# A change to a kernel

A Trainium2 kernel in raw Bass. Each change is traced through the code before it is run; then its result is given, and at the end why.

## The inputs

From the reference program:

~~~python
D_MODEL = 1024
BATCH = 1
SEQ = 512
DEPTH = 2
N_MEM = 256
N_MIXERS = 2
N_GLA = (DEPTH + 1) // 2
N_CONV = DEPTH // 2
GLA_HEADS = 4
GLA_DK = 128
GLA_DV = 256
GLA_QK = GLA_HEADS * GLA_DK
GLA_V = GLA_HEADS * GLA_DV
GLA_GATE_RANK = 16
GLA_GATE_NORM = 16.0
GLA_CHUNK = 64
CONV_CH = D_MODEL
CONV_WIDTH = 31
MEM_HEADS = 4
MEM_DH = 128
MEM_W = MEM_HEADS * MEM_DH
D_FF = 2816
ALPHA = (2 * DEPTH) ** 0.25
BETA = (8 * DEPTH) ** -0.25
LN_EPS = 1e-5
RMS_EPS = 1e-6
GLA_IN = 2 * GLA_QK + 2 * GLA_V + GLA_GATE_RANK + MEM_W
GLA_OUT_IN = GLA_V + MEM_W
CONV_IN = 2 * CONV_CH + MEM_W
CONV_OUT_IN = CONV_CH + MEM_W
kernel_name = "hybrid_gla_conformer_deepnorm_memory"
_drawn_inputs = setup_inputs
def setup_inputs(seed: int = 0) -> dict:
    key = jax.random.key(seed)
    ks = jax.random.split(key, 20)
    nrm = lambda k, shape, s: jax.random.normal(k, shape, jnp.float32) * s
    return {
        "x": nrm(ks[0], (BATCH, SEQ, D_MODEL), 1.0),
        "mem": nrm(ks[1], (BATCH, N_MEM, D_MODEL), 1.0),
        "ln_g": 1.0 + nrm(ks[2], (DEPTH, 3, D_MODEL), 0.01),
        "ln_b": nrm(ks[3], (DEPTH, 3, D_MODEL), 0.01),
        "ffn1_w_gu": nrm(ks[4], (DEPTH, D_MODEL, 2 * D_FF), D_MODEL ** -0.5),
        "ffn1_w_down": nrm(ks[5], (DEPTH, D_FF, D_MODEL), BETA * D_FF ** -0.5),
        "ffn2_w_gu": nrm(ks[6], (DEPTH, D_MODEL, 2 * D_FF), D_MODEL ** -0.5),
        "ffn2_w_down": nrm(ks[7], (DEPTH, D_FF, D_MODEL), BETA * D_FF ** -0.5),
        "mem_w_kv": nrm(ks[8], (DEPTH, D_MODEL, 2 * MEM_W), D_MODEL ** -0.5),
        "gla_w_in": nrm(ks[9], (N_GLA, D_MODEL, GLA_IN), D_MODEL ** -0.5),
        "gla_w_gate2": nrm(ks[10], (N_GLA, GLA_GATE_RANK, GLA_QK), GLA_GATE_RANK ** -0.5),
        "gla_b_gate": nrm(ks[11], (N_GLA, GLA_QK), 0.01),
        "gla_g_onorm": 1.0 + nrm(ks[12], (N_GLA, GLA_DV), 0.01),
        "gla_w_out": nrm(ks[13], (N_GLA, GLA_OUT_IN, D_MODEL), BETA * GLA_OUT_IN ** -0.5),
        "conv_w_in": nrm(ks[14], (N_CONV, D_MODEL, CONV_IN), D_MODEL ** -0.5),
        "conv_w_dw": nrm(ks[15], (N_CONV, CONV_WIDTH, CONV_CH), CONV_WIDTH ** -0.5),
        "conv_b_dw": nrm(ks[16], (N_CONV, CONV_CH), 0.01),
        "conv_ln_g": 1.0 + nrm(ks[17], (N_CONV, CONV_CH), 0.01),
        "conv_ln_b": nrm(ks[18], (N_CONV, CONV_CH), 0.01),
        "conv_w_out": nrm(ks[19], (N_CONV, CONV_OUT_IN, D_MODEL), BETA * CONV_OUT_IN ** -0.5),
    }
def setup_inputs(seed=0):
    import zlib
    import numpy as np
    out = dict(_drawn_inputs(seed))
    spreads = {}
    factors = {'gla_w_gate2': 3.108,
     'gla_b_gate': 24.252,
     'gla_g_onorm': 55.629,
     'conv_b_dw': 8.0,
     'conv_ln_g': 53.668,
     'conv_ln_b': 54.165,
     'mem': 3.328,
     'mem_w_kv': 3.24}
    for name, (base, spread) in spreads.items():
        noise = np.random.default_rng([zlib.crc32(name.encode()), seed]).standard_normal(out[name].shape)
        drawn = base * np.exp(spread * noise) if base else spread * noise
        out[name] = __import__('jax').numpy.asarray(drawn.astype(out[name].dtype))
    for name, factor in factors.items():
        out[name] = (out[name] * factor).astype(out[name].dtype)
    return out
~~~

## The kernel

This version passes the check below. Parts that the changes do not touch are left out, as marked.

~~~python
from contextlib import ExitStack
import concourse.bass as bass
from concourse import mybir
ALU = mybir.AluOpType
ACT = mybir.ActivationFunctionType
F32 = mybir.dt.float32
F32R = mybir.dt.float32r
I32 = mybir.dt.int32
AX_X = mybir.AxisListType.X
P = 128
SEQ = 512
D = 1024
# ... lines 13 to 17 left out
FK = FF // P
# ... lines 19 to 47 left out
DOWN_K = [4, 4, 7, 7]
# ... lines 49 to 55 left out
LATE = 3
TAPS_K = [8, 8, 7, 7]
DIAG_PAIR = [3, 5, 7]
PE_TAPS = sum(TAPS_K)
PLAIN = 2
PER_FFN = 2 * FK - 2 * PLAIN
SUMMED = FK - 2 * PLAIN
KEPT = 6
UP_BANKS = [(2, 3), (6, 7)]
LN_FFN = [0, 2, 3, 6]
LN_GLA_OUT, LN_CONV, LN_CONV_OUT = 1, 4, 5
LN_ROW = {0: 0, 1: 1, 2: 2, 3: 3, 5: 4, 6: 5}
HALVED = [6, 4, 6, 6, DK, 4, 6]
UNIT = [0, 2, 4, 6, 8, 9, 11]
HALF = SEQ // 2
def before(counts):
    return [sum(counts[:i]) for i in range(len(counts))]
Y_BASE = before(HALVED)
# ... lines 74 to 80 stand in the diff
LAST_ROWS = [(0, 0, 0, 4), (0, 1, 0, 4), (1, 0, 0, 4), (1, 1, 0, 2), (1, 1, 2, 2)]
def half_no(ln, h, d):
    return HALF_BASE[ln] + (DK - HALVED[ln]) * h + d - HALVED[ln]
def half_even(ln, h, d):
    first = HALVED[ln]
    return EVEN_BASE[ln] + first // 2 + (DK - first) * h + (d - first) // (1 + h) + 1
def x_base(ln, h=1):
    return DK * (UNIT[ln] + h + 1)
def tokens(ln, h):
    return slice(0, SEQ) if HALVED[ln] == DK else slice(HALF * h, HALF * h + HALF)
def blocks(ln, h):
    return range(TB) if HALVED[ln] == DK else range(2 * h, 2 * h + 2)
RES_BASE = [0, 16, 32, 48, 64, 64, 80]
RES_PER = 2
def gated_by(f, i):
    return PER_FFN * f + (2 * i if isinstance(i, int) and i < PLAIN else 4 * i - 2 * PLAIN)
def summed(f, i, g):
    return SUMMED * f - 2 * PLAIN + 2 * i + g
def build(nc, a, out):
# ... lines 100 to 102 left out
    with ExitStack() as ctx:
        def sem(name):
            return ctx.enter_context(nc.semaphore(name))
        def views(*specs):
            got = []
            with ExitStack() as part:
                for n, (name, shape, dt) in enumerate(specs):
                    got.append(part.enter_context(nc.sbuf_tensor(name, shape, dt)))
# ... lines 111 to 129 left out
        whi = sb("whi", [P, 2, 8, 256], F32R)
        wlo = sb("wlo", [P, 2, 8, 256], F32R)
# ... lines 132 to 147 left out
        h_hi, h_lo = views(("h_hi", [P, FK, SEQ], F32R), ("h_lo", [P, FK, SEQ], F32R))
# ... lines 149 to 190 left out
        bank = [ctx.enter_context(nc.psum_tensor(f"bank{i}", [P, SEQ], F32)) for i in range(8)]
# ... lines 192 to 206 left out
        hi_ready, lo_ready, w_used = sem("hi_ready"), sem("lo_ready"), sem("w_used")
# ... lines 208 to 213 left out
        y_even, y_evac, res_done, u0_ready, u_acc, q_acc, sq_done = (
            sem(n) for n in ("y_even", "y_evac", "res_done", "u0_ready", "u_acc", "q_acc", "sq_done"))
# ... lines 216 to 218 left out
        y_half, u_half, sq_half, q_half = (sem(n) for n in ("y_half", "u_half", "sq_half", "q_half"))
# ... lines 220 to 251 left out
        def _(sp):
            def load(n, s, src, free=None):
                if not isinstance(n, int) or n >= 2:
                    if free is None:
                        sp.wait_ge(lo_ready, n - 1)
# ... lines 257 to 319 left out
            def diagonals(g):
                kc = TAPS_K[g]
                sp.wait_ge(w_used, DIAG_N + g - 1)
# ... lines 323 to 382 left out
            def conv_load(j, free=None):
# ... lines 384 to 386 left out
                if free is None:
                    sp.wait_ge(lo_ready, n + j - 1)
# ... lines 389 to 400 left out
            for j in range(3, 10):
                sp.wait_ge(w_used, n + j - 1)
# ... lines 403 to 423 left out
            for n, (j, b, k0, kn) in enumerate(LAST_ROWS):
# ... lines 425 to 429 left out
                sp.dma_start(to[:, 2 + b, c:c + P * kn], out_tok[:, 4 * j + k0:4 * j + k0 + kn, 2 + b, :]).then_inc(out_stored, 16)
            sp.wait_ge(out_stored, 16 * (DK + len(LAST_ROWS)))
        @block.gpsimd
        def _(pool):
# ... lines 434 to 462 left out
            def rsqrt(ln, h):
                part = slice(blocks(ln, h)[0], blocks(ln, h)[-1] + 1)
# ... lines 465 to 582 left out
        def _(act):
# ... lines 584 to 792 left out
            for n in range(8):
                act.wait_ge(w_used, n + 1)
                if n == 0:
                    act.wait_ge(raw_loaded[0], 32)
                    nc.scalar.copy(whi[:, 0, 0:4, :], raw[:, 0, 0:4, :]).then_inc(third_hi, 1)
                    nc.scalar.copy(whi[:, 0, 4:8, :], raw[:, 0, 4:8, :]).then_inc(hi_ready, 1)
# ... lines 799 to 823 left out
            def step(j, kc=8, width=256):
                act.wait_ge(w_used, GLA_N + j + 1)
# ... lines 826 to 861 left out
            for j in range(8):
                if j < 6:
                    step(4 + j)
                else:
                    act.wait_ge(w_used, GLA_N + 4 + j + 1)
# ... lines 867 to 885 left out
            def r_evac(j):
                act.wait_ge(w_used, GLA_N + 12 + j + 1)
# ... lines 888 to 920 left out
            def conv_step(j, kc=8):
                act.wait_ge(w_used, CONV_N + j + 1)
                split_hi(t0 + (j + 2) // 2, j % 2, kc)
            def gated(j):
                n, b = GLU_EVAC.index(2 * (j + 1)), 2 * (j % 2)
                act.wait_ge(w_used, CONV_N + j + 1)
# ... lines 927 to 996 left out
        def _(dve):
            def split_lo(n, s, kc=8, width=256):
                dve.wait_ge(hi_ready, n + 1)
                if not isinstance(n, int) or n:
                    dve.wait_ge(lo_ready, n)
                nc.vector.tensor_tensor(wlo[:, s, 0:kc, 0:width], raw[:, s, 0:kc, 0:width],
                                        whi[:, s, 0:kc, 0:width].bitcast(F32), ALU.subtract).then_inc(lo_ready, 1)
# ... lines 1004 to 1022 left out
            def h_lo_parts(f, ks):
                for k in ks:
                    dve.wait_ge(h_hi_done, FK * f + k + 1)
                    nc.vector.tensor_tensor(h_lo[:, k, :], hid[:, k, :], h_hi[:, k, :].bitcast(F32), ALU.subtract).then_inc(h_done, 1)
            def plain_pair(f, i):
# ... lines 1028 to 1038 left out
                for t in range(2):
                    dve.wait_ge(w_used, FFN_N[f] + 2 * i + 2)
                    dve.wait_ge(silu_done, gated_by(f, i) + t + 1)
                    nc.vector.tensor_tensor(hid[:, 2 * i + t, :], act_out[t], bank[UP_BANKS[i][t]][:, :], ALU.mult).then_inc(mul_done, 1)
                if i + 1 < PLAIN:
                    split_lo(FFN_N[f] + 2 * i + 3, 1)
            def combine(f, i, g, step):
# ... lines 1046 to 1049 left out
                if step == 0:
                    nc.vector.tensor_scalar(r6, r1, -1.0, None, ALU.mult).then_inc(part_done, 1)
# ... lines 1052 to 1057 left out
                else:
                    nc.vector.tensor_tensor(r5, r6, p5_copy[:, :], ALU.add).then_inc(part_done, 1)
            def summed_pair(f, i):
# ... lines 1061 to 1081 left out
                dve.wait_ge(w_used, n + 2)
                for m, b in enumerate((4, 7, 6, 5)):
                    tok = slice(m % 2 * HALF, m % 2 * HALF + HALF)
                    dve.wait_ge(silu_done, gated_by(f, i) + m + 1)
                    nc.vector.tensor_tensor(hid[:, bass.ds(2 * i + m // 2, 1), tok],
                                            act_out[m // 2][:, tok].rearrange("p (a s) -> p a s", a=1),
                                            bank[b][:, tok].rearrange("p (a s) -> p a s", a=1), ALU.mult).then_inc(mul_done, 1)
            def blk(x, d):
                return x[:, bass.ds(d, 1), :].rearrange("p a s -> p (a s)")
            def add_sum(ln, d):
                dve.wait_ge(y_evac, Y_BASE[ln] + d + 1)
                if isinstance(d, int) and d == 1:
                    dve.wait_ge(u0_ready, ln + 1)
                    nc.vector.tensor_tensor(usum, u[:, 0, :], u[:, 1, :], ALU.add).then_inc(u_acc, 1)
                else:
                    dve.wait_ge(u_acc, ACC_BASE[ln] + d - 1)
                    nc.vector.tensor_tensor(usum, usum, blk(u, d), ALU.add).then_inc(u_acc, 1)
            def add_square(ln, d, t):
                dve.wait_ge(sq_done, Y_BASE[ln] + d + 1)
                if isinstance(d, int) and d == 1:
                    nc.vector.tensor_tensor(qsum, sq[0], sq[1], ALU.add).then_inc(q_acc, 1)
                else:
                    dve.wait_ge(q_acc, ACC_BASE[ln] + d - 1)
                    nc.vector.tensor_tensor(qsum, qsum, sq[t], ALU.add).then_inc(q_acc, 1)
            def take_shift(ln):
                dve.wait_ge(y_evac, Y_BASE[ln] + 1)
                dve.wait_ge(shift_ready, ln + 1)
                nc.vector.tensor_tensor(u[:, 0, :], u[:, 0, :], shift, ALU.subtract).then_inc(u0_ready, 1)
            def scaled_x(ln, d):
                res = RES_BASE[ln] + RES_PER * d
                src = xlo[:, :, :].bitcast(F32)
                if d == 0:
                    nc.vector.tensor_scalar(u[:, 0, :], src[:, 0, :], ALPHA, None, ALU.mult).then_inc(res_done, 1)
                else:
                    nc.vector.scalar_tensor_tensor(out=u[:, d, :], in0=src[:, d, :], scalar=ALPHA, in1=shift,
                                                   op0=ALU.mult, op1=ALU.subtract).then_inc(res_done, 1)
                dve.wait_ge(res_done, res + 1)
                nc.vector.scalar_tensor_tensor(out=u[:, d, :], in0=xhi[:, d, :].bitcast(F32), scalar=ALPHA,
                                               in1=u[:, d, :], op0=ALU.mult, op1=ALU.add).then_inc(res_done, 1)
            def residual_pair(ln, p, n_used, coef, banks, between=None, scaled=()):
                for t in range(2):
# ... lines 1123 to 1127 left out
                    if d not in scaled:
                        scaled_x(ln, d)
                    dve.wait_ge(res_done, RES_BASE[ln] + RES_PER * (d + 1))
                    if t == 0:
                        dve.wait_ge(y_even, EVEN_BASE[ln] + p + 1)
                    else:
                        dve.wait_ge(w_used, n_used)
                    nc.vector.scalar_tensor_tensor(out=u[:, d, :], in0=bank[banks[t]][:, :], scalar=coef, in1=u[:, d, :],
                                                   op0=ALU.mult, op1=ALU.add).then_inc(y_evac, 1)
                    if d == 0:
                        take_shift(ln)
                    else:
                        add_sum(ln, d)
                add_square(ln, 2 * p + 1, 1)
            def half_block(ln, h, d, n_used, coef, banks):
                tok, no = tokens(ln, h), half_no(ln, h, d)
                dve.wait_ge(res_done, RES_BASE[ln] + RES_PER * (d + 1))
                if h == 1 and d % 2:
                    dve.wait_ge(w_used, n_used - (DK - 1 - d) // 2)
                else:
                    dve.wait_ge(y_even, half_even(ln, h, d))
                nc.vector.scalar_tensor_tensor(out=u[:, d, tok], in0=bank[banks[h][d - HALVED[ln]]][:, tok], scalar=coef,
                                               in1=u[:, d, tok], op0=ALU.mult, op1=ALU.add).then_inc(y_half, 1)
                if d == HALVED[ln]:
                    dve.wait_ge(u_acc, ACC_BASE[ln] + HALVED[ln] - 1)
                else:
                    dve.wait_ge(u_half, no)
                dve.wait_ge(y_half, no + 1)
                nc.vector.tensor_tensor(usum[:, tok], usum[:, tok], u[:, d, tok], ALU.add).then_inc(u_half, 1)
            def half_square(ln, h, d):
                tok, no = tokens(ln, h), half_no(ln, h, d)
                if d == HALVED[ln]:
                    dve.wait_ge(q_acc, ACC_BASE[ln] + HALVED[ln] - 1)
                else:
                    dve.wait_ge(q_half, no)
                dve.wait_ge(sq_half, no + 1)
                nc.vector.tensor_tensor(qsum[:, tok], qsum[:, tok], sq[d % 2][:, tok], ALU.add).then_inc(q_half, 1)
            def norm_by_halves(ln, n_used, coef, banks, n):
                if n is not None:
                    split_lo(n, 0)
                half_block(ln, 0, 6, None, coef, banks)
                half_block(ln, 0, 7, None, coef, banks)
                half_square(ln, 0, 6)
                half_square(ln, 0, 7)
                norm(ln, 0)
                half_block(ln, 1, 6, None, coef, banks)
                half_block(ln, 1, 7, n_used, coef, banks)
# ... lines 1175 to 1181 left out
            def spare_split_lo(n):
                dve.wait_ge(hi_ready, n + 1)
                dve.wait_ge(lo_ready, n)
                nc.vector.tensor_tensor(spare_lo[:, 0:DOWN_K[2], :], raw[:, 0, 0:DOWN_K[2], :],
                                        spare_hi[:, 0:DOWN_K[2], :].bitcast(F32), ALU.subtract).then_inc(lo_ready, 1)
            def residual_ffn(f, ln, n0):
                if 0 < f < 3:
                    dve.wait_ge(early_stored, 16 * (EARLY * f + 1))
                for p in range(4):
                    if p == 0:
                        split_lo(n0 + 1, 1, DOWN_K[1])
# ... lines 1193 to 1195 left out
                    else:
                        split_lo(n0 + 4 * p + 2, 0, DOWN_K[2])
                    if p == 0:
                        h_lo_parts(f, range(14, FK))
                    split_lo(n0 + 4 * p + 3, 1, DOWN_K[3])
                    if p < 3:
                        split_lo(n0 + 4 * p + 4, 0, DOWN_K[0])
# ... lines 1203 to 1228 left out
            def statistics(ln, h):
                unit, bs = UNIT[ln] + h, blocks(ln, h)
                part, c0, nb = slice(bs[0], bs[-1] + 1), 2 * bs[0], len(bs)
                dve.wait_ge(stats_mm, unit + 1)
                nc.vector.tensor_scalar(mean_sq[:, c0:c0 + 2 * nb], bank[5][:, c0:c0 + 2 * nb], 1.0 / D, None,
                                        ALU.mult).then_inc(stat_step, 1)
                dve.wait_ge(stat_step, 3 * unit + 1)
                nc.vector.tensor_tensor(sq_mean[:, part], mean_sq[:, c0:c0 + nb], mean_sq[:, c0:c0 + nb],
                                        ALU.mult).then_inc(stat_step, 1)
# ... lines 1238 to 1241 left out
                nc.vector.tensor_scalar(var[:, part], var[:, part], 0.0, LN_EPS, ALU.max, ALU.add).then_inc(var_ready, 1)
            def last_rows(ln):
# ... lines 1244 to 1246 left out
                for n in range(4):
                    j, b = divmod(n, 2)
                    dve.wait_ge(fin_rows, n + 1)
                    nc.vector.scalar_tensor_tensor(out=out_tok[:, 4 * j:4 * j + 4, 2 + b, :],
                                                   in0=bank[ROW_BANK[b][j]][:, :].rearrange("p (k e) -> p k e", k=4),
                                                   scalar=mean_sq[:, 4 + b:5 + b], in1=gain[j].rearrange("p (k e) -> p k e", k=4),
                                                   op0=ALU.subtract, op1=ALU.mult).then_inc(rows_centred, 1)
                dve.wait_ge(rs_ready, unit + 1)
                for j, b, k0, kn in LAST_ROWS[1:]:
                    rows = out_tok[:, 4 * j + k0:4 * j + k0 + kn, 2 + b, :]
                    dve.wait_ge(rows_centred, 2 * j + b + 1)
                    nc.vector.scalar_tensor_tensor(out=rows, in0=rows, scalar=rs[:, 2 + b:3 + b],
                                                   in1=offset[j].rearrange("p (k e) -> p k e", k=4)[:, k0:k0 + kn, :],
                                                   op0=ALU.mult, op1=ALU.add).then_inc(fin_dve, 1)
# ... lines 1261 to 1266 left out
            def norm(ln, h):
                unit, tok, bs = UNIT[ln] + h, tokens(ln, h), blocks(ln, h)
                part = slice(bs[0], bs[-1] + 1)
                statistics(ln, h)
                def centre(k):
                    nc.vector.scalar_tensor_tensor(out=u[:, k, tok], in0=mean_at(ln), scalar=-1.0 / D, in1=u[:, k, tok],
                                                   op0=ALU.mult, op1=ALU.add).then_inc(centred, 1)
                def scale(k):
                    dve.wait_ge(centred, DK * unit + k + 1)
                    nc.vector.tensor_tensor(u[:, k, tok], u[:, k, tok], bank[7][:, tok], ALU.mult).then_inc(normed, 1)
# ... lines 1277 to 1281 left out
                nc.vector.tensor_tensor(
                    diag_rstd[:, tok].rearrange("p (b c) -> p b c", b=n),
                    ident[:, :].rearrange("p (a c) -> p a c", a=1).to_broadcast([P, n, P]),
                    rs[:, part].rearrange("p (b a) -> p b a", a=1).to_broadcast([P, n, P]), ALU.mult).then_inc(rstd_diag, 1)
# ... lines 1286 to 1304 left out
            def maxima(m, h):
# ... lines 1306 to 1312 left out
                nc.vector.tensor_scalar(neg_max, row_max, -MEM_SCALE, None, ALU.mult).then_inc(neg_max_done, 1)
# ... lines 1314 to 1319 left out
            def normalise(m, h):
# ... lines 1321 to 1324 left out
                for b in range(TB):
                    nc.vector.tensor_scalar(probs[:, b, :], probs[:, b, :], inv_sum[:, b:b + 1], None,
                                            ALU.mult).then_inc(p_norm, 1)
# ... lines 1328 to 1350 left out
            nc.vector.tensor_tensor(wlo[:, 0, 4:8, :], raw[:, 0, 4:8, :], whi[:, 0, 4:8, :].bitcast(F32),
                                    ALU.subtract).then_inc(lo_ready, 1)
# ... lines 1353 to 1357 left out
            nc.vector.tensor_tensor(wlo[:, 1, 4:8, :], raw[:, 1, 4:8, :], whi[:, 1, 4:8, :].bitcast(F32),
                                    ALU.subtract).then_inc(lo_ready, 1)
# ... lines 1360 to 1363 left out
            nc.vector.tensor_tensor(wlo[:, 0, 4:8, :], raw[:, 0, 4:8, :], whi[:, 0, 4:8, :].bitcast(F32),
                                    ALU.subtract).then_inc(lo_ready, 1)
# ... lines 1366 to 1372 left out
            def gates():
                for h in range(HEADS):
                    dve.wait_ge(z_mm, h + 1)
                    nc.vector.tensor_scalar(bk[:, h, :], bank[Z_BANK[h]][:, :], prm[:, ROW_GATE + h:ROW_GATE + h + 1], None,
                                            ALU.add).then_inc(gate_in, 1)
                for h in range(HEADS):
# ... lines 1379 to 1383 left out
                    nc.vector.tensor_tensor_scan(bk[:, h, :], reset, gate_exp[h], 0.0, ALU.mult, ALU.add).then_inc(gate_chain, 1)
                dve.wait_ge(gate_chain, 2 * HEADS + 1)
            def decayed(h):
# ... lines 1387 to 1396 left out
                nc.vector.scalar_tensor_tensor(out=qkv[:, h, :], in0=qkv[:, h, :], scalar=GLA_SCALE, in1=exp_a,
                                               op0=ALU.mult, op1=ALU.mult).then_inc(prods, 1)
                dve.wait_ge(exps, 4 * h + 2)
                nc.vector.tensor_tensor(ke[:, h, :], qkv[:, 4 + h, :], exp_b, ALU.mult).then_inc(prods, 1)
                dve.wait_ge(exps, 4 * h + 4)
                nc.vector.tensor_tensor(qkv[:, 4 + h, :], qkv[:, 4 + h, :], exp_a, ALU.mult).then_inc(prods, 1)
            dve.wait_ge(w_used, GLA_N + 4)
# ... lines 1404 to 1430 left out
            for h in range(HEADS):
                s_h = states[:, h % 2, :, :]
                for c in range(7):
# ... lines 1434 to 1436 left out
                    add = bank[6 + c % 2][:, (c // 2 % 2) * 256:(c // 2 % 2) * 256 + 256]
                    if c == 0:
                        nc.vector.tensor_copy(s_h[:, 0, :], add).then_inc(state_done, 1)
                    else:
                        dve.wait_ge(state_done, 7 * h + c)
                        nc.vector.scalar_tensor_tensor(out=s_h[:, c, :], in0=s_h[:, c - 1, :],
                                                       scalar=exp_last[:, h, c:c + 1], in1=add,
                                                       op0=ALU.mult, op1=ALU.add).then_inc(state_done, 1)
# ... lines 1445 to 1447 left out
                nc.vector.tensor_tensor(ke[:, h, :], exp_a, exp_b, ALU.add).then_inc(ss_done, 1)
            dve.wait_ge(rms_mm, 1)
            nc.vector.tensor_scalar(rms_v, bank[4][:, 0:16], 1.0 / 256, RMS_EPS, ALU.mult, ALU.add).then_inc(rms_var, 1)
            dve.wait_ge(rms_rs, 1)
            for h in range(HEADS):
                nc.vector.tensor_tensor(
# ... lines 1454 to 1456 left out
                    ALU.mult).then_inc(rms_diag, 1)
            for h in range(HEADS):
                dve.wait_ge(rms_bcast, h + 1)
                for k in (2 * h, 2 * h + 1):
                    g = ROW_ONORM + k % 2
                    nc.vector.scalar_tensor_tensor(out=u[:, k, :], in0=u[:, k, :], scalar=prm[:, g:g + 1],
                                                   in1=bank[4 + h][:, :], op0=ALU.mult, op1=ALU.mult).then_inc(y_scaled, 1)
                for k in (2 * h, 2 * h + 1):
                    dve.wait_ge(y_scaled, k + 1)
                    dve.wait_ge(gla_evac, 21 + k + 1)
                    nc.vector.tensor_tensor(u[:, k, :], u[:, k, :], r_act(k), ALU.mult).then_inc(y_ready, 1)
# ... lines 1468 to 1478 left out
            def glu(n):
                dve.wait_ge(conv_evac, GLU_EVAC[n])
                row = conv_in[:, GLU_BLOCK[n], PAD:PAD + SEQ]
                nc.vector.tensor_tensor(row, row, act_out[n % 2], ALU.mult).then_inc(glu_done, 1)
# ... lines 1483 to 1487 left out
            def after_diagonals():
                dve.sem_inc(lo_ready, 7 + len(TAPS_K))
            def taps(i, between, lag=0):
                at = {}
                for pos in range(WIDTH + lag):
                    for t, j in ((0, pos), (1, pos - lag)):
# ... lines 1494 to 1500 left out
                        if j == 0 and i < 2:
                            nc.vector.tensor_scalar(u[:, c, :], src, w, prm[:, ROW_BDW + c:ROW_BDW + c + 1],
                                                    ALU.mult, ALU.add).then_inc(taps_done, 1)
                        else:
# ... lines 1505 to 1508 left out
                            nc.vector.scalar_tensor_tensor(out=u[:, c, :], in0=src, scalar=w, in1=u[:, c, :],
                                                           op0=ALU.mult, op1=ALU.add).then_inc(taps_done, 1)
# ... lines 1511 to 1514 left out
            def take_out_shift(i):
                for t in range(2):
# ... lines 1517 to 1520 left out
                    nc.vector.tensor_tensor(u[:, d, :], u[:, d, :], shift, ALU.subtract).then_inc(y_evac, 1)
                    add_sum(LN_CONV, d)
            def last_taps():
                for t in range(2):
                    d = PE_C + t
                    dve.wait_ge(tap_init, 2 + t + 1)
                    for j in range(PE_TAPS, WIDTH):
                        if j > PE_TAPS:
                            dve.wait_ge(taps_done, 6 * WIDTH + (WIDTH - PE_TAPS) * t + j - PE_TAPS)
                        nc.vector.scalar_tensor_tensor(out=u[:, d, :], in0=conv_in[:, d, j:j + SEQ],
                                                       scalar=w_dw[:, d * WIDTH + j:d * WIDTH + j + 1], in1=u[:, d, :],
                                                       op0=ALU.mult, op1=ALU.add).then_inc(taps_done, 1)
            def pe_blocks():
                dve.wait_ge(w_used, DIAG_N + len(TAPS_K))
                for t in range(2):
                    d = PE_C + t
                    dve.wait_ge(taps_done, 6 * WIDTH + (WIDTH - PE_TAPS) * (t + 1))
                    nc.vector.tensor_tensor(u[:, d, :], u[:, d, :], bank[2 + t][:, :], ALU.add).then_inc(y_evac, 1)
# ... lines 1539 to 1549 left out
            dve.sem_inc(y_evac, 1)
# ... lines 1551 to 1562 left out
            dve.sem_inc(y_evac, 2)
# ... lines 1564 to 1572 left out
            dve.wait_ge(x_ready, x_base(LN_CONV, 0) + 1)
            scaled_x(LN_CONV_OUT, 0)
            c_low(range(4, DK))
            dve.wait_ge(x_ready, x_base(LN_CONV, 0) + DK)
            residual_out(LN_CONV_OUT, CONV_OUT_N)
            ffn(3)
        @block.tensor
        def _(pe):
            def mm3_of(to, w_hi, w_lo, k, t, hi, lo, start, stop):
                w = slice(t * P, t * P + P)
                nc.tensor.matmul(to, w_hi[:, k, w], hi, start=start, stop=False)
                nc.tensor.matmul(to, w_hi[:, k, w], lo, start=False, stop=False)
                return nc.tensor.matmul(to, w_lo[:, k, w], hi, start=False, stop=stop)
            def mm3(to, s, k, t, hi, lo, start, stop):
                return mm3_of(to, whi[:, s], wlo[:, s], k, t, hi, lo, start, stop)
            def mm3_half(h, to, w_hi, w_lo, k, t, hi, lo, k_in, start, stop):
                w, tok = slice(t * P, t * P + P), slice(HALF * h, HALF * h + HALF)
                nc.tensor.matmul(to[:, tok], w_hi[:, k, w], hi[:, k_in, tok], start=start, stop=False, skip_group_check=True)
# ... lines 1591 to 1596 stand in the diff
                if ready is not None:
                    last = by_halves(s, banks, xhi, xlo, ready, True)
                else:
                    for k in range(DK):
                        for t, b in enumerate(banks):
                            last = mm3(bank[b][:, :], s, k, t, xhi[:, k, :], xlo[:, k, :], k == 0, k == DK - 1)
                last.then_inc(w_used, 1)
            def by_halves(s, banks, hi, lo, ready, start):
                for k in range(DK + 1):
                    if k < DK:
                        pe.wait_ge(x_hi_ready, ready + k + 1)
                        for t, b in enumerate(banks):
                            for half in (whi, wlo):
                                nc.tensor.matmul(bank[b][:, :], half[:, s, k, t * P:t * P + P], hi[:, k, 0:SEQ],
                                                 start=(start and k == 0 and half is whi), stop=False)
                    if k:
                        pe.wait_ge(x_ready, ready + k)
                        for t, b in enumerate(banks):
                            last = nc.tensor.matmul(bank[b][:, :], whi[:, s, k - 1, t * P:t * P + P], lo[:, k - 1, :],
# ... lines 1616 to 1619 left out
            def sums(ln, h, spread=True):
                tok, bs, no = tokens(ln, h), blocks(ln, h), half_no(ln, h, DK - 1) + 1
                if HALVED[ln] == DK:
# ... lines 1623 to 1625 left out
                if spread:
                    nc.tensor.matmul(mean_at(ln), ones[:, :], usum[:, tok], start=True, stop=True,
                                     skip_group_check=True).then_inc(mean_mm, 1)
                for j, x in enumerate((usum, qsum)):
                    if j and HALVED[ln] == DK:
                        pe.wait_ge(q_acc, ACC_BASE[ln] + DK - 1)
                    elif j:
                        pe.wait_ge(q_half, no)
                    for b in bs:
                        c = 2 * bs[0] + len(bs) * j + b - bs[0]
                        last = nc.tensor.matmul(bank[5][:, c:c + 1], x[:, b * P:(b + 1) * P], ones[:, 0:1],
                                                start=(HALVED[ln] == DK and c == 0), stop=(j == 1 and b == bs[-1]),
                                                skip_group_check=True)
                last.then_inc(stats_mm, 1)
            def spread_rstd(ln, h):
                tok = tokens(ln, h)
                pe.wait_ge(rstd_diag, UNIT[ln] + h + 1)
                nc.tensor.matmul(bank[7][:, tok], ones[:, :], diag_rstd[:, tok], start=True, stop=True,
                                 skip_group_check=True).then_inc(rstd_mm, 1)
            def fed_half(ln, h, s, banks):
# ... lines 1646 to 1661 left out
            def first_chunks(ln, n, banks0, banks1):
                if HALVED[ln] == 4:
                    pe.wait_ge(y_half, half_no(ln, 1, 5) + 1)
                for h in range(2):
                    pe.wait_ge(lo_ready, n + 1)
                    last = fed_half(ln, h, 0, banks0)
                    if h:
                        last.then_inc(w_used, 1)
                    else:
                        pe.wait_ge(lo_ready, n + 2)
                        pe.wait_ge(y_half, half_no(ln, 1, 7) + 1)
# ... lines 1673 to 1677 left out
                    if h:
                        last.then_inc(w_used, 1)
# ... lines 1680 to 1690 left out
            def product(to, w_hi, w_lo, hi, lo, start=False):
                for k in range(4):
                    nc.tensor.matmul(to, w_hi[:, k], hi[:, k], start=(start and k == 0), stop=False, skip_group_check=True)
                    nc.tensor.matmul(to, w_hi[:, k], lo[:, k], start=False, stop=False, skip_group_check=True)
                    last = nc.tensor.matmul(to, w_lo[:, k], hi[:, k], start=False, stop=(k == 3), skip_group_check=True)
                return last
            def seven_products(f, i, g):
# ... lines 1698 to 1700 left out
                def weight(rows, cols):
                    return whi[:, g, rows, cols], wlo[:, g, rows, cols]
# ... lines 1703 to 1708 left out
                top, low, left, right = slice(0, 4), slice(4, 8), slice(0, P), slice(P, 2 * P)
                early, late = slice(0, HALF), slice(HALF, SEQ)
                pe.wait_ge(mul_done if g else silu_done, gated_by(f, i))
                pe.wait_ge(lo_ready, FFN_N[f] + 2 * i + g + 1)
# ... lines 1713 to 1722 left out
                product(r6, *weight(low, right), *x_sum(3)).then_inc(w_used, 1)
            def down_pair(f, p):
                ln, n = LN_FFN[f], FFN_N[f] + FK + 4 * p
                k0 = 0
                for c, kc in enumerate(DOWN_K):
                    pe.wait_ge(lo_ready, n + c + 1)
                    if p == 0:
                        pe.wait_ge(h_done, FK * f + k0 + kc)
                    if c == 0 and p == 0:
                        pe.wait_ge(silu_done, PER_FFN * (f + 1))
                    elif c == 0 and p == 1:
                        pe.wait_ge(mul_done, PER_FFN * (f + 1))
                    for t in range(2):
                        for k in range(k0, k0 + kc):
                            last = mm3(bank[DOWN_BANKS[p][t]][:, :], c % 2, k - k0, t, h_hi[:, k, :], h_lo[:, k, :],
                                       k == 0, k == FK - 1)
                        if t == 1:
                            last.then_inc(w_used, 1)
                        elif c == len(DOWN_K) - 1:
                            last.then_inc(y_even, 1)
# ... lines 1743 to 1757 stand in the diff
                        if h == 1 and t == 1:
                            last.then_inc(w_used, 1)
                        elif c == 3:
# ... lines 1761 to 1769 stand in the diff
            def shift_sum(ln, b=4):
                pe.wait_ge(y_evac, Y_BASE[ln] + 1)
                nc.tensor.matmul(bank[b][:, :], ones[:, :], u[:, 0, :], start=True, stop=True).then_inc(shift_mm, 1)
            def ffn(f, between=None):
                plain_pair(f, 0, between)
                for i in range(1, PLAIN):
                    plain_pair(f, i)
                pe.wait_ge(t_ready, 4 * f + 4)
                with pe.Fori(PLAIN, FK // 2) as i:
                    seven_products(f, i, 0)
                    seven_products(f, i, 1)
                down_pair(f, 0)
                shift_sum(LN_FFN[f])
                for p in range(1, 3):
                    down_pair(f, p)
                down_halves(f)
            def out_a(ln, n0, p, m, mo_hi, mo_lo, ts=(0, 1)):
                pe.wait_ge(lo_ready, n0 + p + 1)
# ... lines 1788 to 1791 left out
                if ts[-1] == 1:
                    last.then_inc(w_used, 1)
            def out_b(ln, n0, p, y_h, y_l, base):
                pe.wait_ge(lo_ready, n0 + 2 + p + 1)
                if p == 0 and base is not None:
                    by_halves(0, (0, 1), y_h, y_l, base, False).then_inc(w_used, 1)
                    return
                w_hi, w_lo = (whi[:, p], wlo[:, p]) if base is None else (b_hi_c, b_lo_c)
                for t in range(2):
                    for k in range(B_K):
                        if p == 0 and t == 0:
                            pe.wait_ge(y_done, k + 1)
                        last = mm3_of(bank[OUT_BANKS[p][t]][:, :], w_hi, w_lo, k, t, y_h[:, k, :], y_l[:, k, :], False, k == B_K - 1)
                        if p == 1 and t == 0 and k == 3:
                            shift_sum(ln)
                    last.then_inc(w_used if t else y_even, 1)
            def out_halves(ln, n0, mo_hi, mo_lo, y_h, y_l):
                spare = a_spare(ln)
                for h in range(2):
                    for p in range(2):
                        pe.wait_ge(lo_ready, n0 + 7 + p)
                        if h == 0:
                            pe.wait_ge(y_evac, Y_BASE[ln] + 2 * p + 2)
                        else:
                            pe.wait_ge(y_half, half_no(ln, 0, 5 + 2 * p) + 1)
                        for t in range(2):
                            to = bank[OUT_BANKS[2][h][2 * p + t]]
                            for k in range(A_K):
                                mm3_half(h, to, spare[:, 0, A_K * p:A_K * p + A_K], spare[:, 1, A_K * p:A_K * p + A_K], k, t,
# ... lines 1821 to 1825 left out
                            else:
                                last.then_inc(w_used, 1 if p else 3)
# ... lines 1828 to 1880 left out
            def x_part(k0):
                pe.wait_ge(x_loaded[k0 // 4], 16)
# ... lines 1883 to 1900 left out
            for n in range(8):
                if n >= 3:
                    pe.wait_ge(lo_ready, n + 1)
                if n >= 2:
                    pe.wait_ge(kv_evac, 2 * (n - 1))
                if n % 4 < 2:
                    for k in range(DK):
                        if n == 0:
# ... lines 1909 to 1911 left out
                            elif k == 4:
                                pe.wait_ge(lo_ready, 1)
                        elif n == 1 and k == 0:
                            pe.wait_ge(second_lo, 1)
                        elif n == 1 and k == 4:
                            pe.wait_ge(lo_ready, 2)
                        for t in range(2):
                            last = mm3(bank[2 * (n % 2) + t][:, 0:NMEM], n % 2, k, t, mem_hi[:, k, :], mem_lo[:, k, :], k == 0, k == DK - 1)
                else:
                    for j in range(MB):
                        to, rows = bank[2 * (n % 2) + j][:, 0:256], slice(j * P, (j + 1) * P)
                        for k in range(DK):
                            if n == 2 and j == 0 and k == 0:
                                pe.wait_ge(third_lo, 1)
                            elif n == 2 and j == 0 and k == 4:
                                pe.wait_ge(lo_ready, 3)
# ... lines 1928 to 1930 left out
                last.then_inc(w_used, 1)
# ... lines 1932 to 1948 left out
            def values(j):
                pe.wait_ge(lo_ready, n0 + 4 + j + 1)
                for b in range(TB):
                    to = bank[2 * (j % 2) + b // 2][:, (b % 2) * 256:(b % 2) * 256 + 256]
                    tok = slice(b * P, (b + 1) * P)
                    for k in range(DK):
                        nc.tensor.matmul(to, xhi[:, k, tok], whi[:, j % 2, k, :], start=(k == 0), stop=False, skip_group_check=True)
                        nc.tensor.matmul(to, xhi[:, k, tok], wlo[:, j % 2, k, :], start=False, stop=False, skip_group_check=True)
                        last = nc.tensor.matmul(to, xlo[:, k, tok], whi[:, j % 2, k, :], start=False, stop=(k == DK - 1),
                                                skip_group_check=True)
                last.then_inc(w_used, 1)
            def gates_of_r(first, count):
                for i in range(first, first + count):
                    j, k = divmod(i, DK)
                    if k == 0:
                        pe.wait_ge(lo_ready, n0 + 12 + j + 1)
# ... lines 1965 to 1970 left out
                    if k == DK - 1:
                        last.then_inc(w_used, 1)
            def low_rank():
                for s in range(2):
                    pe.wait_ge(lo_ready, n0 + 2 + s + 1)
# ... lines 1976 to 1983 left out
                    last.then_inc(w_used, 1)
# ... lines 1985 to 2085 left out
            def diag_chunk(g, between=None):
# ... lines 2087 to 2097 left out
                last.then_inc(w_used, 1)
            def conv_chunk(j, read=None):
                if read is not None:
                    pe.wait_ge(conv_evac, read)
# ... lines 2102 to 2192 left out
~~~

## The check

Each version is built for the chip and then run in the instruction-level simulator with its race detector on. The run must end, and the outputs must be finite and agree with the reference within bounds. A version can fail by a data race, a semaphore race, a deadlock, NaN or inf, wrong values, a read of memory that it has not written, or a refusal by the build. The simulator fills memory that was never written with NaN and refuses most reads of bytes that still belong to an earlier tile.

## Change 1, to the kernel above

~~~diff
--- before.py
+++ after.py
@@ -74,7 +74,7 @@
 ACC_BASE = before([d - 1 for d in HALVED])
 HALF_BASE = before([2 * (DK - d) for d in HALVED])
 EVEN_BASE = before([6, 8, 6, 6, 0, 8, 6])
-DOWN_BANKS = [(0, 1), (6, 7), (2, 3), ((0, 1), (6, 4))]
+DOWN_BANKS = [(0, 1), (6, 7), (2, 3), ((6, 4), (6, 4))]
 OUT_BANKS = [(0, 1), (2, 3), ((0, 1, 2, 3), (0, 1, 2, 3))]
 FIN_BANK = [7, 6, 4, 7]
 ROW_BANK = [(2, 3), (0, 1)]
@@ -1591,6 +1591,11 @@
                 nc.tensor.matmul(to[:, tok], w_hi[:, k, w], lo[:, k_in, tok], start=False, stop=False, skip_group_check=True)
                 return nc.tensor.matmul(to[:, tok], w_lo[:, k, w], hi[:, k_in, tok], start=False, stop=stop,
                                         skip_group_check=True)
+            def mm3_whole(to, w_hi, w_lo, k, t, hi, lo, k_in, start):
+                w = slice(t * P, t * P + P)
+                nc.tensor.matmul(to[:, :], w_hi[:, k, w], hi[:, k_in, :], start=start, stop=False, skip_group_check=True)
+                nc.tensor.matmul(to[:, :], w_hi[:, k, w], lo[:, k_in, :], start=False, stop=False, skip_group_check=True)
+                return nc.tensor.matmul(to[:, :], w_lo[:, k, w], hi[:, k_in, :], start=False, stop=False, skip_group_check=True)
             def chunk(n, s, banks, ready=None, split=True):
                 if split:
                     pe.wait_ge(lo_ready, n + 1)
@@ -1743,15 +1748,22 @@
                     k0 += kc
             def down_halves(f):
                 ln, n = LN_FFN[f], FFN_N[f] + FK + 12
+                def whole(c):
+                    k0 = sum(DOWN_K[:c])
+                    pe.wait_ge(lo_ready, n + c + 1)
+                    if c == 0:
+                        pe.wait_ge(y_evac, Y_BASE[ln] + 4)
+                    for t in range(2):
+                        for k in range(k0, k0 + DOWN_K[c]):
+                            last = mm3_whole(bank[DOWN_BANKS[3][0][t]], whi[:, c], wlo[:, c], k - k0, t, h_hi, h_lo, k, k == 0)
+                    last.then_inc(w_used, 1)
                 def part(h, c):
                     k0 = sum(DOWN_K[:c])
                     w_hi, w_lo = (spare_hi, spare_lo) if c == 2 else (whi[:, c % 2], wlo[:, c % 2])
                     pe.wait_ge(lo_ready, n + c + 1)
-                    if c == 0:
-                        pe.wait_ge(y_evac, Y_BASE[ln] + (4 if h else 2))
                     for t in range(2):
                         for k in range(k0, k0 + DOWN_K[c]):
-                            last = mm3_half(h, bank[DOWN_BANKS[3][h][t]], w_hi, w_lo, k - k0, t, h_hi, h_lo, k, k == 0,
+                            last = mm3_half(h, bank[DOWN_BANKS[3][h][t]], w_hi, w_lo, k - k0, t, h_hi, h_lo, k, False,
                                             k == FK - 1)
                             if h == 1 and c == 3 and t == 0 and k == k0 + 1:
                                 spread_rstd(ln, 0)
@@ -1761,9 +1773,8 @@
                             last.then_inc(y_even, 1)
                         if h == 1 and c == 2 and t == 0:
                             sums(ln, 0)
-                for c in range(2):
-                    part(0, c)
-                    part(1, c)
+                whole(0)
+                whole(1)
                 for h in range(2):
                     part(h, 2)
                     part(h, 3)
~~~

### Trace

1. The diff, hunk by hunk.
 - `DOWN_BANKS[3]` goes from `((0, 1), (6, 4))` to `((6, 4), (6, 4))`. Token half 0 of blocks 6 and 7 moves from banks 0 and 1 into banks 6 and 4, beside half 1.
 - New `mm3_whole`: three matmuls over all 512 columns of `to`, with `start` given and `stop=False`.
 - New `whole(c)`: chunks 0 and 1 for both halves, with waits on `lo_ready` and `y_evac` and one `w_used` increment.
 - `part` loses its `c == 0` wait on `y_evac`, and its start flag becomes `False`.
 - The driver calls `whole(0)`, `whole(1)`, then the unchanged `part(h, 2)`, `part(h, 3)` for each h.

2. Operands of `mm3_whole`. `whi[:, c]` with c = 0 or 1 has shape [P, 8, 256]; `w_hi[:, k, w]` is 128 columns. `h_hi[:, k_in, :]` is [P, 512] F32R. The output is 512 fp32, exactly one 2 KiB bank. Stationary and moving sizes are legal. `whole(0)` uses k 0..3 and `whole(1)` k 4..7, so `k - k0` stays in 0..3. Nothing is out of range.

3. Start flags. `k == 0` is true only in `whole(0)`, once per t, on the first product (`start=start`). It clears the bits of bank 6 (t = 0) and bank 4 (t = 1) and sets all 512 columns. `whole(1)` adds. `part(0, 2)` with k = 8..14 and `part(0, 3)` with k = 15..21 add to columns 0:256; `part(1, ...)` adds to 256:512. Each column gets k = 0..21 once. Could another start in banks 6 or 4 clear the bits halfway? Inside the sequence stand `spread_rstd(ln, 0)`, which starts bank 7, and `sums(ln, 0)`, which writes bank 5 and `mean_at(ln)`. The definition of `mean_at` is left out. Before the change, though, bank 4 and bank 6 already held open half 1 sums at that same `sums` call, and a start there would have cleared them. The new layout keeps those same open sums at that point, and half 0 is finished by then. The arithmetic holds.

4. Is it safe to overwrite banks 6 and 4 at `whole(0)`? `pe.wait_ge(y_evac, Y_BASE[ln] + 4)` covers blocks 0..3. Pair 1 used banks 6 and 7, and its reads are blocks 2 and 3. Bank 4 held the product of `shift_sum`. `take_shift` waits for `shift_ready`, and the DVE issues it before blocks 1..3; who reads bank 4 to make `shift` is left out, but the count of 4 is the one that half 1 used for these same banks. Banks 0 and 1 are no longer written, so their dropped wait for `+ 2` protects nothing.

5. Counts. Formerly `w_used` rose at `h == 1 and t == 1` for c = 0 and 1; now it rises once at the end of each `whole`. The total is the same. `y_even` rises only at c == 3. For ln = 0, three pairs give 3; `part(0, 3)` gives 4 and 5; `part(1, 3)` t = 0 gives 6. `half_even(0, 0, 6)` = 3 + 0 + 1 = 4, `half_even(0, 0, 7)` = 5, `half_even(0, 1, 6)` = 6. These match. The `+ 4` wait now stands before all of chunk 0, but chunk 0 released `w_used` only after that wait in the old order too. No new cycle shows.

6. The sharing of a bank between halves. On the DVE, `half_block(ln, 0, 6, ...)` waits for `y_even` 4 and reads `bank[banks[h][d - HALVED[ln]]][:, tok]`. The call that passes `banks` is left out; with the table entry this is bank 6, columns 0:256. `half_block(ln, 0, 7, ...)` waits for 5 and reads bank 4, columns 0:256. On the PE, after `part(0, 3)` comes `part(1, 2)`: it waits `lo_ready >= n + 3`, then with t = 0 issues 21 matmuls into bank 6, columns 256:512. Does anything make the first of them follow the DVE read of bank 6?

7. Waits on the PE after `y_even` reaches 4: `part(0, 3)` t = 1 has none in its loop; `part(1, 2)` has only `lo_ready` n + 3, which `part(0, 2)` had already met. `part` no longer has a `y_evac` wait, and never had one for c = 2. The first PE instruction that depends on half 0 being read is `sums(ln, 0)`, called under `if h == 1 and c == 2 and t == 0`, which stands after the t = 0 loop. Its second part waits for `q_half`, `no` = `half_no(ln, 0, 7) + 1` = 2 for ln = 0. By DVE order that covers both half 0 reads, but the 21 writes to bank 6 are already issued. So the DVE read of bank 6 and the PE writes to bank 6 are unordered.

8. Does bank 4 suffer too? Its half 1 writes are t = 1 of `part(1, 2)`, after `sums(ln, 0)`, whose `q_half` wait follows `half_block(ln, 0, 7)` and the squares of both blocks. Bank 4 is ordered. Later, `half_block(ln, 1, 6)` reads bank 6 while the PE writes bank 4 in `part(1, 3)` t = 1: different banks. Only the bank 6 pair is open.

9. Do disjoint columns excuse it? The Trainium skill's PSUM page says that two engines on one bank and 32-partition quadrant collide even at disjoint columns, raising `PSUM_COLLISION` with wrong reads; guarding must go by bank. Both accesses here span all 128 partitions. `out_halves`, which also puts both halves in one bank, has `pe.wait_ge(y_half, half_no(ln, 0, 5 + 2 * p) + 1)` before half 1; `down_halves` has no counterpart. Before the change half 0 sat in banks 0 and 1, so none was needed.

10. Could timing hide it? The 21 matmuls of `part(0, 3)` t = 1 lie between the release of the read and the first write, so on many schedules a prompt DVE read ends first. That is elapsed time and not an order: the DVE may arrive late from its splits.

11. Weighing. Values, counts and start flags hold, and no deadlock shows. The fault met first is the unordered pair on bank 6, in the first FFN's `down_halves`: `half_block(ln, 0, 6)` reading and `part(1, 2)` t = 0 writing. The forecast is a report of a PSUM bank conflict; the remaining doubt is whether the detector judges by order or by actual overlap.

Verdict before the run: it fails with a data race (chance of passing: 17 in 100).

### Result

The version failed with a data race.

~~~text
PsumBankConflict: PSUM bank conflict (core 0): PE WRITE(bank6) and the earlier DVE READ(bank6) both use PSUM bank 6, partitions 0-31, and nothing orders them: the earlier instruction is DVE instruction #271 and engine PE is only synchronized with DVE instructions through #269.
Prior Instruction I-3807 : DVE TensorScalarPtr wait:S[y_even]>=4 out=[dt.float32@u_set+3072:[[4096, 128], [1, 256]]] in=[dt.float32@bank6_set:[[512, 128], [1, 256]], 0.5, dt.float32@u_set+3072:[[4096, 128], [1, 256]]] op0=AluOpType.mult reverse0=False op1=AluOpType.add reverse1=False apply_transpose=False is_tensor_scalar_addr=False is_scalar_tensor_tensor=True is_tensor_tensor_scan=False negate_second_output=False  update:S[y_half]++1
Current Instruction I-8199 :  PE Matmult wait:S[lo_ready]>=45 out=[dt.float32@bank6_set+256:[[512, 128], [1, 256]]] in=[dt.float32r@h_hi_set+4352:[[11264, 128], [1, 256]], dt.float32r@xhi_set+256:[[4096, 128], [1, 128]]] start_tensor_calc=False stop_tensor_calc=False tile_size=(128, 128) tile_position=(0, 0) 
~~~

## Trying a fix

Steps 6 and 7 found this fault: DVE I-3807, after `y_even` >= 4, is `half_block(0, 0, 6)` reading bank 6, columns 0:256; PE I-8199 is the first matmul of `part(1, 2)`, with only its `lo_ready` >= 45. The repair must supply the missing `y_half` wait there.

~~~diff
--- before.py
+++ after.py
@@ -1777,4 +1777,6 @@
                 whole(1)
                 for h in range(2):
+                    if h:
+                        pe.wait_ge(y_half, half_no(ln, 0, 6) + 1)
                     part(h, 2)
                     part(h, 3)
~~~

`half_block(ln, 0, 6)` raises `y_half` to the awaited count with its read of bank 6, so the half 1 writes follow it. Bank 4 stays behind the `q_half` wait in `sums(ln, 0)`. A deadlock is unlikely: that later wait already needs this read, and the 21 matmuls between raise no semaphore. The count starts at 1 for ln = 0. What remains is a conflict hidden in left-out uses of banks 4 or 6. Chance of passing: 88 in 100.

The patched version passed the check.

The run confirms that the wait on `y_half` before `part(1, 2)` orders the bank 6 pair, without a deadlock or a further fault; the patched version was not run on a chip. It cures the fault and keeps `mm3_whole` and the shared banks. It gives up the freedom of the 21 half 1 matmuls of t = 0 to start before the DVE's read ends. `out_halves` already has its own wait, so no other printed place needs mending.

## Why change 1 failed

The rule that decides the case is in the Trainium skill's PSUM page and in the message: accesses by two engines to one bank and quadrant must be ordered by the program, even for disjoint columns. Before the change the table kept half 0 in banks 0 and 1 and half 1 in banks 6 and 4, so the read and the later writes never met in one bank. By that page an overlap on a chip raises `PSUM_COLLISION` and mostly spoils the read.

The trace in hindsight. The cause is the one the trace gave. Steps 6 and 7 decided it, and step 9 supplied the bank rule.

The doubt in step 11, order or actual overlap, is settled for the checker: "nothing orders them". Step 3 rested on the omitted `mean_at`, step 4 on the omitted reader of bank 4, step 6 on the omitted call that passes `banks`; the message confirms bank 6 for the last. Step 8's claim that bank 4 is ordered was not reached by the failing run; the patched version passed with no wait added for bank 4, which bears it out.

To carry over. When a change puts two halves of an output into one PSUM bank, check that each TensorE write of one half and the other engine's read of the other half are ordered, one way or the other, wherever they touch the same 32-partition quadrant, even where the columns are disjoint.
